# A change to a kernel

A Trainium2 kernel in Tile. Each change is traced through the code before it is run; then its result is given, and at the end why.

## The inputs

From the reference program:

~~~python
D_MODEL = 1024
BATCH = 1
SEQ = 1024
DEPTH = 2
HEAD_DIM = 64
N_A_LAYERS = DEPTH // 2
N_B_LAYERS = DEPTH - N_A_LAYERS
MAIN_W = (3 * D_MODEL) // 4
DIFF_HEADS = MAIN_W // (2 * HEAD_DIM)
DIFF_W = DIFF_HEADS * 2 * HEAD_DIM
SB_HEADS = MAIN_W // HEAD_DIM
SB_W = SB_HEADS * HEAD_DIM
MEM_HEADS = 4
MEM_LEN = 256
MEM_W = D_MODEL - MAIN_W
MEM_HEAD_DIM = MEM_W // MEM_HEADS
MIX_W = DIFF_W + MEM_W
A_IN = 3 * DIFF_W + MEM_W + MIX_W
B_IN = SB_W + MEM_W + MIX_W
ROPE_DIM = HEAD_DIM // 4
ROPE_THETA = 500000.0
BLOCK = 128
EPS = 1e-6
kernel_name = "yoco_diffattn_stickbreak_memory_hybrid"
_drawn_inputs = setup_inputs
def setup_inputs(seed: int = 0) -> dict:
    key = jax.random.key(seed)
    ks = jax.random.split(key, 24)
    nrm = lambda k, shape: jax.random.normal(k, shape, jnp.float32)
    gain = lambda k, shape: 1.0 + 0.02 * nrm(k, shape)
    s_in = D_MODEL ** -0.5
    return {
        "x": nrm(ks[0], (BATCH, SEQ, D_MODEL)),
        "mem": nrm(ks[1], (BATCH, MEM_LEN, D_MODEL)),
        "positions": jnp.broadcast_to(jnp.arange(SEQ, dtype=jnp.int32), (BATCH, SEQ)),
        "a_norm": gain(ks[2], (N_A_LAYERS, D_MODEL)),
        "a_w_in": nrm(ks[3], (N_A_LAYERS, D_MODEL, A_IN)) * s_in,
        "a_q_norm": gain(ks[4], (N_A_LAYERS, HEAD_DIM)),
        "a_k_norm": gain(ks[5], (N_A_LAYERS, HEAD_DIM)),
        "a_lambda_q1": 0.1 * nrm(ks[6], (N_A_LAYERS, HEAD_DIM)),
        "a_lambda_k1": 0.1 * nrm(ks[7], (N_A_LAYERS, HEAD_DIM)),
        "a_lambda_q2": 0.1 * nrm(ks[8], (N_A_LAYERS, HEAD_DIM)),
        "a_lambda_k2": 0.1 * nrm(ks[9], (N_A_LAYERS, HEAD_DIM)),
        "a_subln": gain(ks[10], (N_A_LAYERS, 2 * HEAD_DIM)),
        "a_w_out": nrm(ks[11], (N_A_LAYERS, MIX_W, D_MODEL)) * (MIX_W ** -0.5),
        "kv_norm": gain(ks[12], (D_MODEL,)),
        "w_kv_shared": nrm(ks[13], (D_MODEL, 2 * SB_W)) * s_in,
        "b_norm": gain(ks[14], (N_B_LAYERS, D_MODEL)),
        "b_w_in": nrm(ks[15], (N_B_LAYERS, D_MODEL, B_IN)) * s_in,
        "b_w_out": nrm(ks[16], (N_B_LAYERS, MIX_W, D_MODEL)) * (MIX_W ** -0.5),
        "mem_norm": gain(ks[17], (DEPTH, D_MODEL)),
        "mem_w_kv": nrm(ks[18], (DEPTH, D_MODEL, 2 * MEM_W)) * s_in,
        "mem_q_norm": gain(ks[19], (DEPTH, MEM_HEAD_DIM)),
        "mem_k_norm": gain(ks[20], (DEPTH, MEM_HEAD_DIM)),
    }
def setup_inputs(seed=0):
    import zlib
    import numpy as np
    out = dict(_drawn_inputs(seed))
    spreads = {}
    factors = {'a_norm': 3.328,
     'a_q_norm': 7.348,
     'a_k_norm': 6.316,
     'a_lambda_q1': 5.236,
     'a_lambda_k2': 8.0,
     'a_subln': 6.139,
     'kv_norm': 8.0,
     'b_norm': 8.0,
     'mem_norm': 8.0,
     'mem_q_norm': 8.0,
     'mem_k_norm': 8.0}
    for name, (base, spread) in spreads.items():
        noise = np.random.default_rng([zlib.crc32(name.encode()), seed]).standard_normal(out[name].shape)
        drawn = base * np.exp(spread * noise) if base else spread * noise
        out[name] = __import__('jax').numpy.asarray(drawn.astype(out[name].dtype))
    for name, factor in factors.items():
        out[name] = (out[name] * factor).astype(out[name].dtype)
    return out
~~~

## The kernel

This version passes the check below. Parts that the changes do not touch are left out, as marked.

~~~python
from contextlib import ExitStack
import concourse.bass as bass
import concourse.tile as tile
from concourse import mybir
from concourse._compat import with_exitstack
from concourse.masks import make_identity
F32 = mybir.dt.float32
F32R = mybir.dt.float32r
BF16 = mybir.dt.bfloat16
AF = mybir.ActivationFunctionType
ALU = mybir.AluOpType
AX = mybir.AxisListType
PSUM = bass.MemoryType.PSUM
EPS = 1e-6
LAMBDA_INIT = 0.2
NEG = -1e30
HP = 150
NH = 6
TWO_PI = 6.283185307179586476925286766559
GA, GKV, GB, GM, GS = 0, 8, 16, 24, 40
def _parts(value, bits, n):
    import math
    out = []
    for _ in range(n):
        m, e = math.frexp(value)
        q = math.ldexp(math.floor(m * 2 ** bits), e - bits)
        out.append(q)
        value -= q
        if value <= 0.0:
            break
    return out
@with_exitstack
def trunk(ctx: ExitStack, tc: tile.TileContext, xT, memT, pos, gains, vecs, wA, wAm, wAg, wAo,
          wB, wBm, wBg, wBo, wM, invf, out):
    nc = tc.nc
    P = 128
    V, S, G, T = nc.vector, nc.scalar, nc.gpsimd, nc.tensor
    cst = ctx.enter_context(tc.tile_pool(name="cst", bufs=1))
    hp = ctx.enter_context(tc.tile_pool(name="hp", bufs=2))
    wp = ctx.enter_context(tc.tile_pool(name="wp", bufs=11))
    rawp = ctx.enter_context(tc.tile_pool(name="rawp", bufs=4))
    kp = ctx.enter_context(tc.tile_pool(name="kp", bufs=3))
    vp = ctx.enter_context(tc.tile_pool(name="vp", bufs=3))
    qp = ctx.enter_context(tc.tile_pool(name="qp", bufs=6))
    ep = ctx.enter_context(tc.tile_pool(name="ep", bufs=4))
    wtp = ctx.enter_context(tc.tile_pool(name="wtp", bufs=2))
    wk = ctx.enter_context(tc.tile_pool(name="wk", bufs=2))
    sm = ctx.enter_context(tc.tile_pool(name="sm", bufs=4))
    slp = ctx.enter_context(tc.tile_pool(name="slp", bufs=5))
    drp = ctx.enter_context(tc.tile_pool(name="drp", bufs=1, space=bass.MemoryType.DRAM))
    psc = ctx.enter_context(tc.tile_pool(name="psc", bufs=3, space=PSUM))
    ppj = ctx.enter_context(tc.tile_pool(name="ppj", bufs=2, space=PSUM))
    ptr = ctx.enter_context(tc.tile_pool(name="ptr", bufs=3, space=PSUM))
    y_dr = [drp.tile([2, 8, P, 512], F32, name=f"y_dr{l}") for l in range(2)]
    kv_dr = drp.tile([P, 2, 512], F32, name="kv_dr")
    x1_dr = drp.tile([2, P, 8, 512], F32, name="x1_dr")
    identF = cst.tile([P, P], F32, name="identF")
    make_identity(nc, identF)
    identR = cst.tile([P, P], F32R, name="identR")
    V.tensor_copy(identR, identF)
    maskA = cst.tile([P, 512], BF16, name="maskA")
    V.memset(maskA, 0.0)
    G.affine_select(out=maskA[:, 384:], in_=maskA[:, 384:], pattern=[[-1, P]], compare_op=ALU.is_ge, fill=NEG,
                    base=0, channel_multiplier=1)
    onesD = cst.tile([P, 1], F32, name="onesD")
    V.memset(onesD, 1.0 / 1024.0)
    onesV = cst.tile([P, 1], F32, name="onesV")
    V.memset(onesV, 1.0 / 128.0)
    mhalf = cst.tile([P, 8], F32, name="mhalf")
    V.memset(mhalf, -0.5)
    gn = cst.tile([P, 41], F32, name="gn")
    nc.scalar.dma_start(gn, gains)
    vb = cst.tile([P, 6, 64], F32, name="vb")
    nc.scalar.dma_start(vb, vecs[0:6].partition_broadcast(P))
    V.tensor_scalar(vb[:, 0:6:2, :], vb[:, 0:6:2, :], 0.125, None, ALU.mult)
    pos_i = cst.tile([P, 8], mybir.dt.int32, name="pos_i")
    nc.scalar.dma_start(pos_i, pos)
    def tt(eng, out_, a, b, op):
        eng.tensor_tensor(out_, a, b, op)
    def urgent(off=HP):
        return tc.high_priority(offset=off)
    def rsqrt_pool(t, n):
        with urgent():
            G.tensor_tensor(t, t, mhalf[:, :n], ALU.pow)
    def load_w(src, n, gcols=(), way="pool"):
        raw = rawp.tile([P, 384], F32, name="raw", tag="raw")
        nc.sync.dma_start(raw[:, :n], src)
        w = wp.tile([P, 2, 384], F32R, name="w", tag="w")
        if way == "vector" and gcols:
            for a, b, g in gcols:
                S.activation(w[:, 0, a:b], raw[:, a:b], AF.Copy, scale=g)
                V.scalar_tensor_tensor(w[:, 1, a:b], raw[:, a:b], g, w[:, 0, a:b].bitcast(F32),
                                       ALU.mult, ALU.subtract)
# ... lines 94 to 101 left out
        return w
    def load_packed(src, gbase=None, way="pool"):
        ws = []
        flat = src.rearrange("p k m -> p (k m)")
        for i, k0 in enumerate((0, 3, 6)):
            n = min(3, 8 - k0)
            gc = ()
            if gbase is not None:
                gc = [(j * P, (j + 1) * P, gn[:, gbase + k0 + j:gbase + k0 + j + 1]) for j in range(n)]
            ws.append(load_w(flat[:, k0 * P:(k0 + n) * P], n * P, gc, way))
        return lambda part, kt: ws[kt // 3][:, part, (kt % 3) * P:(kt % 3 + 1) * P]
    r_t = [cst.tile([P, 8], F32, name=f"r_t{l}") for l in range(2)]
    er_t = [cst.tile([P, 8], F32, name=f"er_t{l}") for l in range(2)]
    rb = cst.tile([P, 1024], F32, name="rb")
    def squares(a, x, first):
        if first:
            S.activation(a[:, 0, :], x, AF.Square)
        else:
            S.activation(a[:, 1, :], x, AF.Square)
            tt(V, a[:, 0, :], a[:, 0, :], a[:, 1, :], ALU.add)
    def load_x(src, c, gbase, l, hs, pool, m, st=None):
        st = {} if st is None else st
        def piece(i):
            if i == 0:
                hs[c] = hp.tile([P, 2, 8, 512], F32R, name="h", tag="h")
                if l == 0:
                    st["a"] = ep.tile([P, 2, 512], F32, name="accs", tag="e")
            h = hs[c]
            xs = pool.tile([P, m, 512], F32, name="xs", tag="wT" if pool is wtp else "e")
            nc.sync.dma_start(xs, src[:, m * i:m * i + m, :])
            for j in range(m):
                kt = m * i + j
                if l == 0:
                    squares(st["a"], xs[:, j, :], kt == 0)
                if gbase is None:
                    S.copy(h[:, 0, kt, :], xs[:, j, :])
                    tt(V, h[:, 1, kt, :], xs[:, j, :], h[:, 0, kt, :].bitcast(F32), ALU.subtract)
                else:
                    g = gn[:, gbase + kt:gbase + kt + 1]
                    S.activation(h[:, 0, kt, :], xs[:, j, :], AF.Copy, scale=g)
                    V.scalar_tensor_tensor(h[:, 1, kt, :], xs[:, j, :], g, h[:, 0, kt, :].bitcast(F32),
                                           ALU.mult, ALU.subtract)
        r = r_t[l][:, 4 * c:4 * c + 4]
        def norms():
            ms = ptr.tile([P, 512], F32, name="ms", tag="tr")
            for b in range(4):
                T.matmul(ms[:, b:b + 1], st["a"][:, 0, b * P:(b + 1) * P], onesD, start=True, stop=True)
            V.tensor_scalar(r, ms[:, :4], EPS, None, ALU.add)
            V.tensor_scalar(er_t[l][:, 4 * c:4 * c + 4], r, EPS, None, ALU.mult)
            rsqrt_pool(r, 4)
        def rows():
            t = ptr.tile([P, 512], F32, name="rows", tag="tr")
            for b in range(4):
                T.matmul(t[:, b * P:(b + 1) * P], r[:, b:b + 1].broadcast_to([P, P]), identF,
                         start=True, stop=True)
            S.copy(rb[:, c * 512:(c + 1) * 512], t)
        return [(0, lambda i=i: piece(i)) for i in range(8 // m)], [(40, norms), (880, rows)]
    rope = cst.tile([P, 2, 8, 2, 16], F32, name="rope", tag="tab")
    cg, sg = rope[:, 0], rope[:, 1]
    keep = {}
    def stick_mask():
        m = keep["m"] = cst.tile([P, 1024], BF16, name="stick", tag="tab")
        V.memset(m, 0.0)
        G.affine_select(out=m[:, 896:], in_=m[:, 896:], pattern=[[-1, P]], compare_op=ALU.is_gt, fill=1.0,
                        base=0, channel_multiplier=1)
    def rope_tables():
        tab = ep.tile([P, 12, 64], F32, name="tab", tag="e")
# ... lines 169 to 174 left out
        MAGIC = 12582912.0
        big = TWO_PI * 4096.0
        V.tensor_scalar(m, ang, 1.0 / big, MAGIC, ALU.mult, ALU.add)
        V.tensor_scalar(m, m, MAGIC, None, ALU.subtract)
        for c in _parts(big, 7, 8):
            V.scalar_tensor_tensor(ang, m, -c, ang, ALU.mult, ALU.add)
        V.tensor_scalar(n, ang, 1.0 / TWO_PI, MAGIC, ALU.mult, ALU.add)
        V.tensor_scalar(n, n, MAGIC, None, ALU.subtract)
        for c in _parts(TWO_PI, 11, 4):
            V.scalar_tensor_tensor(ang, n, -c, ang, ALU.mult, ALU.add)
        pi = 3.1415925
        V.tensor_scalar(ang, ang, pi, -pi, ALU.min, ALU.max)
        S.activation(ra, ang, AF.Abs)
        hpi = tab[:, 8, :1]
        V.memset(hpi, TWO_PI / 4.0)
        S.activation(sn, ang, AF.Sin)
        S.activation(cs, ra, AF.Sin, scale=-1.0, bias=hpi)
        sn3 = sn.rearrange("p (b f) -> p b f", f=8)
        cs3 = cs.rearrange("p (b f) -> p b f", f=8)
        nsn = tab[:, 9, :]
        V.tensor_scalar(nsn, sn, -1.0, None, ALU.mult)
        nsn3 = nsn.rearrange("p (b f) -> p b f", f=8)
        for qk in range(2):
            gv = vb[:, qk, :]
            for half in range(2):
                sl = slice(half * 8, half * 8 + 8)
                so = slice(8 - half * 8, 16 - half * 8)
                tt(V, cg[:, :, qk, sl], cs3, gv[:, sl].unsqueeze(1).broadcast_to([P, 8, 8]), ALU.mult)
                tt(V, sg[:, :, qk, sl], nsn3 if half == 0 else sn3,
                   gv[:, so].unsqueeze(1).broadcast_to([P, 8, 8]), ALU.mult)
    nlam = cst.tile([P, 1], F32, name="nlam")
    def lambdas():
        lv = ep.tile([P, 6, 64], F32, name="lv", tag="e")
        nc.scalar.dma_start(lv[:, 0:4, :], vecs[6:10].partition_broadcast(P))
        t = lv[:, 4:6, :]
        d = sm.tile([P, 2], F32, name="ld", tag="ld", bufs=1)
        for i in range(2):
            tt(V, t[:, i, :], lv[:, 2 * i, :], lv[:, 2 * i + 1, :], ALU.mult)
        V.tensor_reduce(d, t, AX.X, ALU.add)
        S.activation(d, d, AF.Exp)
        tt(V, nlam, d[:, 1:2], d[:, 0:1], ALU.subtract)
        V.tensor_scalar(nlam, nlam, LAMBDA_INIT, None, ALU.subtract)
    def new_nat():
        return wk.tile([P, 10, 64], F32R, name="nat", tag="nat", bufs=3)
    def head_rs(ps, ng, er):
        sq = wk.tile([P, 256], F32, name="sq", tag="sq")
        S.activation(sq[:, :ng * 64], ps[:, :ng * 64], AF.Square, scale=0.125)
        ss = sm.tile([P, 4], F32, name="ss", tag="ss")
        V.tensor_reduce(ss[:, :ng], sq[:, :ng * 64].rearrange("p (g d) -> p g d", d=64), AX.X, ALU.add)
        V.tensor_scalar(ss[:, :ng], ss[:, :ng], er, None, ALU.add)
        rsqrt_pool(ss[:, :ng], ng)
        return ss
    def split_qk(A4, scale=None):
        nat = new_nat()
        kd = A4[:, 1, :, :].unsqueeze(2).broadcast_to([P, 2, 2, 64])
        kh = nat[:, 4:8, :].rearrange("p (c e) d -> p c e d", c=2)
        if scale is None:
            S.copy(nat[:, 0:4:3, :], A4[:, 0, :, :])
            S.copy(kh, kd)
        else:
            S.activation(nat[:, 0:4:3, :], A4[:, 0, :, :], AF.Copy, scale=scale)
            S.activation(kh, kd, AF.Copy, scale=scale)
        for i, (lo, hi) in enumerate(((1, 0), (8, 4))):
            o, a, h = nat[:, lo:lo + 2, :], A4[:, i, :, :], nat[:, hi:hi + 4:3, :].bitcast(F32)
            if scale is None:
                tt(G, o, a, h, ALU.subtract)
            else:
                V.scalar_tensor_tensor(o, a, scale, h, ALU.mult, ALU.subtract)
        return nat
    C512, C384, C256 = 648, 489, 327
    def mixed(main, fill):
        r = []
        tm, tf = sum(c for c, _ in main) or 1, sum(c for c, _ in fill) or 1
        i = j = 0
        dm = df = 0.0
        while i < len(main) or j < len(fill):
            if j >= len(fill) or (i < len(main) and dm / tm <= df / tf):
                r.append(main[i])
                i, dm = i + 1, dm + main[i][0]
            else:
                r.append(fill[j])
                j, df = j + 1, df + fill[j][0]
        return r
    def merge(main, fill):
        for _, f in mixed(main, fill):
            f()
    def mm3(o, a, b, first, last):
        T.matmul(o, a[0], b[0], start=first, stop=False)
        T.matmul(o, a[0], b[1], start=False, stop=False)
        T.matmul(o, a[1], b[0], start=False, stop=last)
    def P_chunks(u, b, hs):
        st = {}
        def go(kt):
            if kt == 0:
                st["ps"] = ppj.tile([P, 512], F32, name="pq", tag="pj")
            h, tok, w = hs[b // 4], slice((b % 4) * P, (b % 4 + 1) * P), u.ws[kt]
            mm3(st["ps"][:, :u.n], (h[:, 0, kt, tok], h[:, 1, kt, tok]), (w[:, 0, :u.n], w[:, 1, :u.n]),
                kt == 0, kt == 7)
            if kt == 7:
                u.evac(b, st["ps"])
        c = C384 if u.n == 384 else C256
        return [(c, lambda kt=kt: go(kt)) for kt in range(8)]
    def first_P(u, hs):
        st = []
        def go(kt):
            if kt == 0:
                st.extend(psc.tile([P, 512], F32, name="pq0", tag="sc") for _ in range(3))
                st.append(ptr.tile([P, 512], F32, name="pq0", tag="tr"))
            for b in range(4):
                h, tok, w = hs[0], slice(b * P, (b + 1) * P), u.ws[kt]
                mm3(st[b][:, :u.n], (h[:, 0, kt, tok], h[:, 1, kt, tok]), (w[:, 0, :u.n], w[:, 1, :u.n]),
                    kt == 0, kt == 7)
        def ev(b):
            u.evac(b, st[b])
        return [(4 * C384, lambda kt=kt: go(kt)) for kt in range(8)], [(0, lambda b=b: ev(b)) for b in range(4)]
    silu = {}
    def gate_chunks(l, t, wf, hs, c):
        st = {}
        def go(kt):
            if kt == 0:
                st["ps"] = ppj.tile([P, 512], F32, name="pg", tag="pj")
            f, h, ps = wf[t], hs[c], st["ps"]
            mm3(ps, (f(0, kt), f(1, kt)), (h[:, 0, kt, :], h[:, 1, kt, :]), kt == 0, kt == 7)
            if kt < 7:
                return
            tok = slice(c * 512, c * 512 + 512)
            sl = silu[(l, t, c)] = slp.tile([P, 512], F32, name="sl", tag="sl")
            if l == 0:
                tt(V, sl, ps, rb[:, tok], ALU.mult)
                S.activation(ps, sl, AF.Abs)
                S.activation(ps, ps, AF.Tanh, scale=0.5)
                for o in (0, 256):
                    e = wk.tile([P, 256], F32, name="ge", tag="tmp")
                    G.tensor_scalar(e, sl[:, o:o + 256], 0.0, None, ALU.min)
                    S.activation(e, e, AF.Exp)
                    V.scalar_tensor_tensor(e, ps[:, o:o + 256], 1.0, e, ALU.add, ALU.mult)
                    V.scalar_tensor_tensor(sl[:, o:o + 256], e, 0.5, sl[:, o:o + 256], ALU.mult, ALU.mult)
            else:
                tt(V, sl, ps, rb[:, tok], ALU.mult)
                S.activation(ps, sl, AF.Sigmoid)
                tt(V, sl, sl, ps, ALU.mult)
        return [(C512, lambda kt=kt: go(kt)) for kt in range(8)]
    def silu_cols(l, t, c):
        return silu[(l, t, c // 2)][:, c % 2 * 256:c % 2 * 256 + 256]
    def T_chunks(u, b):
        def keys():
            nat = u.nat[b]
            t = ptr.tile([P, 512], F32, name="ta", tag="tr")
            for i in range(3):
                T.transpose(t.bitcast(F32R)[:, i * P:(i + 1) * P], nat[:, 4 + 2 * i:6 + 2 * i, :], identR)
            o = (b % 4) * P
            with urgent():
                S.copy(u.k[b // 4][:, :, o:o + P], t[:, :384].rearrange("p (g t) -> p g t", g=3))
        def queries():
            nat = u.nat.pop(b)
            t = ptr.tile([P, 512], F32, name="tb", tag="tr")
            for i in range(2):
                T.transpose(t.bitcast(F32R)[:, i * P:(i + 1) * P], nat[:, 2 * i:2 * i + 2, :], identR)
            q = qp.tile([P, 2, P], F32R, name="q", tag="q")
            with urgent():
                S.copy(q, t[:, :256].rearrange("p (g t) -> p g t", g=2))
            u.q[b] = q
        return [(400, keys), (400, queries)]
    def pieces_of(b):
        L = (b + 1) * P
        return [(o, min(512, L - o)) for o in range(0, L, 512)]
    def scores(u, c, b, i):
        o, n = pieces_of(b)[i]
        rows = slice(64 * c, 64 * c + 64)
        q, k = u.q[b], u.k[i]
        sc = psc.tile([P, 512], F32, name="sc", tag="sc")
        m = max(n, 256)
        T.matmul(sc[:, :m], q[:, c, :], k[:, c, :m], start=True, stop=False)
        T.matmul(sc[:, :m], q[rows, c, :], k[rows, 2, :m], start=False, stop=True)
        return sc[:, :n]
    def scores_cost(n):
        return 2 * 0.4245 * max(n, 256) + 30
    def to_wT(w, nk, wT, qo, k0=0):
        t = ptr.tile([P, 512], F32, name="tw", tag="tr")
        for j in range(nk):
            T.transpose(t[:, j * P:(j + 1) * P], w[:, j * P:(j + 1) * P], identF)
        t3 = t[:, :nk * P].rearrange("p (k q) -> p k q", k=nk)
        hi = wT[:, 0, k0:k0 + nk, qo:qo + P]
        with urgent():
            S.copy(hi, t3)
            tt(V, wT[:, 1, k0:k0 + nk, qo:qo + P], t3, hi.bitcast(F32), ALU.subtract)
    def new_wT(n):
        return [wtp.tile([P, 2, 4, 256], F32R, name="wT", tag="wT") for _ in range(n)]
    def causal_wT(u, b, key):
        cc = b // 2
        ng = (2 * cc + 2 + 3) // 4
        def go(g):
            if b % 2 == 0 and g == 0:
                u.wT = new_wT(ng)
                k = 2 * cc + 1
                G.memset(u.wT[k // 4][:, :, k % 4, 0:P].bitcast(F32), 0.0)
            n = min(4, b + 1 - 4 * g)
            to_wT(u.w[key][:, g * 512:g * 512 + n * P], n, u.wT[g], (b % 2) * P)
            if g == (b + 4) // 4 - 1:
                u.w.pop(key)
        return [(109 * min(4, b + 1 - 4 * g), lambda g=g: go(g)) for g in range((b + 4) // 4)]
    def store_y(l, t, c, y):
        nc.sync.dma_start(y_dr[l][c // 2, t, :, (c % 2) * 256:(c % 2) * 256 + 256], y)
    splits = {}
    def y_split(l, c):
        if (l, c) not in splits:
            splits[(l, c)] = hp.tile([P, 2, 8, 512], F32R, name="yh", tag="h")
        return splits[(l, c)]
    def halves(l, t, c, P0, P1):
        tmp = wk.tile([P, 256], F32, name="tmp", tag="tmp")
        y = wk.tile([P, 256], F32, name="y", tag="y")
        S.copy(tmp[0:64, :], P0[64:128, :])
        S.copy(tmp[64:128, :], P1[0:64, :])
        tt(V, y[0:64, :], P0[0:64, :], tmp[0:64, :], ALU.add)
        tt(V, y[64:128, :], P1[64:128, :], tmp[64:128, :], ALU.add)
        tt(G, y, y, silu_cols(l, t, c), ALU.mult)
        yh = y_split(l, c // 2)
        o = slice(c % 2 * 256, c % 2 * 256 + 256)
        S.copy(yh[:, 0, t, o], y)
        tt(G, yh[:, 1, t, o], y, yh[:, 0, t, o].bitcast(F32), ALU.subtract)
    rmem = cst.tile([P, 2], F32, name="rmem")
    ermem = cst.tile([P, 2], F32, name="ermem")
    class MemUnit:
        n = 256
        def __init__(self, l):
            self.l = l
            self.nat, self.q, self.w = {}, {}, {}
        def kv_products(self, banks):
            l = self.l
            st = {}
            def go(kt):
                if kt == 0:
                    pool, tag = banks
                    st["ps"] = [pool.tile([P, 512], F32, name="pm", tag=tag) for _ in range(2)]
                    if l == 0:
                        st["acc"] = wk.tile([P, 256], F32, name="accm", tag="y")
                x = rawp.tile([P, 384], F32, name="raw", tag="raw")[:, :256]
                nc.sync.dma_start(x, memT[:, kt, :])
                g = gn[:, GM + 8 * l + kt:GM + 8 * l + kt + 1]
                hm = wp.tile([P, 2, 384], F32R, name="hm", tag="w")
                S.activation(hm[:, 0, :256], x, AF.Copy, scale=g)
                V.scalar_tensor_tensor(hm[:, 1, :256], x, g, hm[:, 0, :256].bitcast(F32),
                                       ALU.mult, ALU.subtract)
                if l == 0:
                    acc = st["acc"]
                    S.activation(acc if kt == 0 else x, x, AF.Square)
                    if kt:
                        tt(V, acc, acc, x, ALU.add)
                ws = [load_w(wM[l, :, kt, 256 * i:256 * i + 256], 256, way="vector") for i in range(2)]
                for mb in range(2):
                    tok = slice(mb * P, mb * P + P)
                    for i in range(2):
                        mm3(st["ps"][mb][:, 256 * i:256 * i + 256], (hm[:, 0, tok], hm[:, 1, tok]),
                            (ws[i][:, 0, :256], ws[i][:, 1, :256]),
                            kt == 0 and i == 0, kt == 7 and i == 1)
            def take():
                if l == 0:
                    ms = ptr.tile([P, 512], F32, name="ms", tag="tr")
                    for b in range(2):
                        T.matmul(ms[:, b:b + 1], st["acc"][:, b * P:(b + 1) * P], onesD, start=True, stop=True)
                    V.tensor_scalar(rmem, ms[:, :2], EPS, None, ALU.add)
                    V.tensor_scalar(ermem, rmem, EPS, None, ALU.mult)
                    rsqrt_pool(rmem, 2)
                self.kv = []
                for mb in range(2):
                    raw = slp.tile([P, 512], F32, name="kvp", tag="sl")
# ... lines 441 to 445 left out
        def kv_chunks(self):
            l = self.l
            st = {}
            def stats():
                self.km = kp.tile([P, 6, 256], F32R, name="km", tag="k")
                self.vm = vp.tile([P, 2, 4, 2, 64], F32R, name="vm", tag="v")
                st["nat"] = []
                for mb in range(2):
                    ps = self.kv[mb]
                    if l == 1:
                        ps = slp.tile([P, 512], F32, name="kvm", tag="sl")
# ... lines 457 to 462 left out
                    v3 = ps[:, 256:512].rearrange("p (g d) -> p g d", d=64)
                    S.activation(self.vm[:, mb, :, 0, :], v3, AF.Copy, scale=r)
                    V.scalar_tensor_tensor(self.vm[:, mb, :, 1, :], v3, r, self.vm[:, mb, :, 0, :].bitcast(F32),
                                           ALU.mult, ALU.subtract)
                    st["nat"].append(A3)
            def prep(mb, i):
                A3 = st["nat"][mb][:, 2 * i:2 * i + 2, :]
                nat = st["t", mb, i] = new_nat()
                S.copy(nat[:, 0:4, :].rearrange("p (h e) d -> p h e d", e=2),
                       A3.unsqueeze(2).broadcast_to([P, 2, 2, 64]))
                tt(V, nat[:, 4:6, :], A3, nat[:, 0:4:2, :].bitcast(F32), ALU.subtract)
            def turn(mb, i):
                nat = st["t", mb, i]
                ta = ptr.tile([P, 512], F32, name="ta", tag="tr")
                for h in range(3):
                    T.transpose(ta.bitcast(F32R)[:, h * P:(h + 1) * P], nat[:, 2 * h:2 * h + 2, :], identR)
                m = slice(mb * P, mb * P + P)
                S.copy(self.km[:, 2 * i:2 * i + 2, m], ta[:, :256].rearrange("p (g t) -> p g t", g=2))
                S.copy(self.km[:, 4 + i, m], ta[:, 256:384])
# ... lines 482 to 484 left out
        def evac(self, b, ps):
            l = self.l
            rs = head_rs(ps, 4, er_t[l][:, b:b + 1])
            A = wk.tile([P, 256], F32, name="A", tag="A")
# ... lines 489 to 499 left out
        def T(self, b):
            def go():
                nat = self.nat.pop(b)
                ta = ptr.tile([P, 512], F32, name="ta", tag="tr")
                for h in range(4):
                    T.transpose(ta.bitcast(F32R)[:, h * P:(h + 1) * P], nat[:, 2 * h:2 * h + 2, :], identR)
                q = [qp.tile([P, 2, P], F32R, name="q", tag="q") for _ in range(2)]
                for i in range(2):
                    S.copy(q[i], ta[:, 256 * i:256 * i + 256].rearrange("p (g t) -> p g t", g=2))
                self.q[b] = q
            return [(224, go)]
        def S(self, b):
            st = {}
            def go(i):
                if i == 0:
                    st["e"] = ep.tile([P, 1032], F32, name="e", tag="e")
                    st["l"] = sm.tile([P, 4], F32, name="ls", tag="ls")
                sc = psc.tile([P, 512], F32, name="sc", tag="sc")
                q, km = self.q[b], self.km
                rows = slice(64 * i, 64 * i + 64)
                for j in range(2):
                    o = sc[:, j * 256:(j + 1) * 256]
                    T.matmul(o, q[j][:, i, :], km[:, 2 * j + i, :], start=True, stop=False)
                    T.matmul(o, q[j][rows, i, :], km[rows, 4 + j, :], start=False, stop=True)
                nm = sm.tile([P, 2], F32, name="nm", tag="nm")
                V.tensor_reduce(nm, sc.rearrange("p (h m) -> p h m", h=2), AX.X, ALU.max, negate=True)
                e, ls = st["e"][:, 512 * i:512 * i + 512], st["l"][:, 2 * i:2 * i + 2]
                for j in range(2):
                    sl = slice(j * 256, (j + 1) * 256)
                    S.activation(e[:, sl], sc[:, sl], AF.Exp, bias=nm[:, j:j + 1], accum_out=ls[:, j:j + 1])
                V.reciprocal(ls, ls)
                for j in range(2):
                    sl = slice(j * 256, (j + 1) * 256)
                    with urgent():
                        G.tensor_scalar(e[:, sl], e[:, sl], ls[:, j:j + 1], 0.0, ALU.mult, ALU.add)
                if i == 1:
                    self.q.pop(b)
                    self.w[b] = st["e"]
            return [(440, lambda i=i: go(i)) for i in range(2)]
        def W(self, b):
            def go(i):
                if b % 2 == 0 and i == 0:
                    self.wT = new_wT(2)
                to_wT(self.w[b][:, i * 512:(i + 1) * 512], 4, self.wT[i], (b % 2) * P)
                if i == 1:
                    self.w.pop(b)
            def av(i):
                t = ptr.tile([P, 512], F32, name="av", tag="tr")
                for h in range(2):
                    o = t[:, h * 256:(h + 1) * 256]
                    for kb in range(2):
                        st = self.vm[:, kb, 2 * i + h, :, :]
                        wt = self.wT[h][:, :, 2 * i + kb, :]
                        T.matmul(o, st, wt[:, 0, :], start=(kb == 0), stop=False)
                        T.matmul(o, st, wt[:, 1, :], start=False, stop=(kb == 1))
                halves(self.l, 6 + i, b // 2, t[:, 0:256], t[:, 256:512])
            r = [(436, lambda i=i: go(i)) for i in range(2)]
            return r, ([(872, lambda i=i: av(i)) for i in range(2)] if b % 2 else []), []
    class DiffUnit:
        n = 384
        def __init__(self, h):
            self.h = h
            self.k, self.v, self.nat, self.q, self.w, self.l2 = [], [], {}, {}, {}, {}
        def evac(self, b, ps):
            if b % 4 == 0:
                self.k.append(kp.tile([P, 3, 512], F32R, name="k", tag="k"))
                self.v.append(vp.tile([P, 4, 2, P], F32R, name="v", tag="v"))
            r = r_t[0][:, b:b + 1]
            rs = head_rs(ps, 4, er_t[0][:, b:b + 1])
            A = wk.tile([P, 256], F32, name="A", tag="A")
            B = wk.tile([P, 64], F32, name="B", tag="B", bufs=1)
# ... lines 571 to 582 left out
            v = self.v[b // 4][:, b % 4, :, :]
            S.activation(v[:, 0, :], ps[:, 256:384], AF.Copy, scale=r)
            V.scalar_tensor_tensor(v[:, 1, :], ps[:, 256:384], r, v[:, 0, :].bitcast(F32),
                                   ALU.mult, ALU.subtract)
# ... lines 587 to 589 left out
        def T(self, b):
            return T_chunks(self, b)
        def S(self, b):
            L = (b + 1) * P
# ... lines 594 to 596 left out
            def go(c, i):
                if c == 0 and i == 0:
                    if b % 2 == 0:
                        self.l2[b // 2] = sm.tile([P, 2], F32, name="l2", tag="l2")
                    st["l"] = sm.tile([P, 2, 2], F32, name="lsd", tag="ls")
                if i == 0:
                    st["m"] = sm.tile([P, 2], F32, name="nmd", tag="nm")
                    st["sc"] = []
                sc = scores(self, c, b, i)
                st["sc"].append(sc)
                nm, n = st["m"], ps[i][1]
                if i < len(ps) - 1:
                    V.reduce_max(nm[:, 1:2], sc, AX.X)
                    return
                V.tensor_tensor_reduce(sc, sc, maskA[:, 512 - n:], 1.0, NEG, ALU.add, ALU.max, nm[:, 0:1])
                V.tensor_scalar(nm[:, 0:1], nm[:, 0:1], nm[:, 1:2] if two else -1.0, -1.0 if two else None,
                                ALU.max if two else ALU.mult, ALU.mult if two else ALU.bypass)
                e = ep.tile([P, 1032], F32, name="e", tag="e")
                st["e"].append(e)
                for j, (o, n) in enumerate(ps):
                    S.activation(e[:, o:o + n], st["sc"][j], AF.Exp, bias=nm[:, 0:1],
                                 accum_out=st["l"][:, j, c:c + 1])
                if c == 0:
# ... lines 620 to 624 left out
                rat = sm.tile([P, 1], F32, name="rat", tag="rat")
# ... lines 626 to 632 left out
        def W(self, b):
# ... lines 634 to 638 left out
            def av(k0, k1):
                if k0 == 0:
                    st["av"] = ptr.tile([P, 512], F32, name="av", tag="tr")
# ... lines 642 to 650 left out
                sq = wk.tile([P, 256], F32, name="sqo", tag="sq")
                S.activation(sq, o, AF.Square)
                og = wk.tile([P, 256], F32, name="og", tag="tmp")
                V.scalar_tensor_tensor(og, o, gn[:, GS:GS + 1], silu_cols(0, self.h, c), ALU.mult, ALU.mult)
                st["sq"], st["og"] = sq, og
            def fin1():
                sp = ptr.tile([P, 512], F32, name="st", tag="tr")
                for j in range(2):
                    T.matmul(sp[:, j:j + 1], st["sq"][:, j * P:(j + 1) * P], onesV, start=True, stop=True)
                rr = sm.tile([P, 2], F32, name="rr", tag="rr")
                tt(V, rr, sp[:, :2], self.l2.pop(c), ALU.add)
                rsqrt_pool(rr, 2)
                st["rr"] = rr
            def fin2():
                bc = ptr.tile([P, 512], F32, name="bc", tag="tr")
                for j in range(2):
                    T.matmul(bc[:, j * P:(j + 1) * P], st["rr"][:, j:j + 1].broadcast_to([P, P]), identF,
                             start=True, stop=True)
                y = wk.tile([P, 256], F32, name="y", tag="y")
                V.scalar_tensor_tensor(y, st["og"], 1.0 - LAMBDA_INIT, bc[:, :256], ALU.mult, ALU.mult)
                store_y(0, self.h, c, y)
            return (r, [(654, lambda k=k: av(k, k + 2)) for k in range(0, b + 1, 2)], [(20, fin1), (440, fin2)])
    class StickUnit:
        n = 384
        def __init__(self, h):
            self.h = h
            self.k, self.v, self.nat, self.q, self.w = [], [], {}, {}, {}
        def evac(self, b, ps):
            if b % 4 == 0:
                self.k.append(kp.tile([P, 3, 512], F32R, name="k", tag="k"))
                self.v.append(vp.tile([P, 4, 4, 64], F32R, name="v", tag="v"))
            r = r_t[1][:, b:b + 1]
            self.nat[b] = split_qk(ps[:, :256].rearrange("p (a c d) -> p a c d", a=2, c=2), r)
            v = self.v[b // 4][:, b % 4, :, :]
            pv = ps[:, 256:384].rearrange("p (c d) -> p c d", c=2)
            S.activation(v[:, 0:4:3, :], pv, AF.Copy, scale=r)
            V.scalar_tensor_tensor(v[:, 1:3, :], pv, r, v[:, 0:4:3, :].bitcast(F32), ALU.mult, ALU.subtract)
        def T(self, b):
            return T_chunks(self, b)
        def S(self, bc):
            b, c = bc
            L = (b + 1) * P
            ps = pieces_of(b)
            st = {}
            def go(i):
                if i == 0:
                    st["b"] = ep.tile([P, 1032], F32, name="be", tag="e")
                    st["u"] = ep.tile([P, 1032], F32, name="u", tag="e")
                be, u = st["b"], st["u"]
                o, n = ps[i]
                sc = scores(self, c, b, i)
                S.activation(u[:, o:o + n], sc, AF.Sigmoid, scale=-0.125)
                S.activation(be[:, o:o + n], sc, AF.Sigmoid, scale=0.125)
                if i < len(ps) - 1:
                    return
# ... lines 706 to 716 left out
        def W(self, bc):
# ... lines 718 to 722 left out
            def av(k0, k1):
                if c == 0 and k0 == 0:
                    self.avt = wk.tile([P, 256], F32, name="avt", tag="tmp")
                if k0 == 0:
                    self.avp = ptr.tile([P, 512], F32, name="av", tag="tr")
# ... lines 728 to 735 left out
                if c == 0:
                    self.y = wk.tile([P, 256], F32, name="y", tag="y")
                tmp = self.avt
                lo, hi = (slice(0, 64), slice(64, 128))
                d, s_ = (lo, hi) if c == 0 else (hi, lo)
                S.copy(tmp[d, :], o[s_, :])
                tt(V, self.y[d, :], o[d, :], tmp[d, :], ALU.add)
                if c == 1:
                    tt(G, self.y, self.y, silu_cols(1, self.h, cc), ALU.mult)
                    store_y(1, self.h, cc, self.y)
            return r, [(436, lambda k=k: av(k, k + 2)) for k in range(0, b + 1, 2)], []
    def out_proj(l, c, wo):
        st = {}
        x1_st[c] = st
        def load(t):
            yh = y_split(l, c)
            ys = vp.tile([P, 2, 512], F32, name="ys", tag="v")
            nc.sync.dma_start(ys, y_dr[l][c, t:t + 2].rearrange("t p n -> p t n"))
            S.copy(yh[:, 0, t:t + 2, :], ys)
            tt(V, yh[:, 1, t:t + 2, :], ys, yh[:, 0, t:t + 2, :].bitcast(F32), ALU.subtract)
        def go(m, i):
            if i == 0:
                st["f", m] = load_packed(wo[m], way="vector")
                st["ps", m] = ppj.tile([P, 512], F32, name="po", tag="pj")
                if m % 2 == 0:
                    st["res"] = vp.tile([P, 2, 512], F32, name="res", tag="v")
# ... lines 762 to 764 left out
            if i == 7:
                res = st["res"][:, m % 2, :]
                tt(V, res, ps, res, ALU.add)
                if l == 0:
                    if m == 0:
                        st["a"] = kp.tile([P, 2, 512], F32, name="accs", tag="k")
# ... lines 771 to 777 left out
    def spread(a, b):
        return [x for i in range(len(a)) for x in [a[i]] + b[i * len(b) // len(a):(i + 1) * len(b) // len(a)]]
    def plan(l, mem, hs):
        wq, wg, wm = (wA, wAg, wAm) if l == 0 else (wB, wBg, wBm)
        gl = None if l == 0 else GB
        gm = () if l == 0 else [(0, 256, GB)]
        gh = () if l == 0 else [(0, 128, GB), (128, 384, GKV)]
        U = DiffUnit if l == 0 else StickUnit
        groups = [U(h) for h in range(NH)] + [mem]
        wf, fills, ts, ss = {}, {}, {}, {}
        def add(d, n, items):
            d.setdefault(n, []).extend(items)
        def load_gate(t):
            return [(0, lambda: wf.__setitem__(t, load_packed(wg[t], gl)))]
        def load_u(u, ways=("pool",) * 8):
            u.ws = [None] * 8
            src, n, gb = (wm, 256, gm) if u is mem else (wq[u.h], 384, gh)
            def go(kt):
                gc = [(a, b, gn[:, g + kt:g + kt + 1]) for a, b, g in gb]
                u.ws[kt] = load_w(src[:, kt, :], n, gc, ways[kt])
            return [(0, lambda kt=kt: go(kt)) for kt in range(8)]
        def gates(t):
            return gate_chunks(l, t, wf, hs, 0) + gate_chunks(l, t, wf, hs, 1)
        for g, u in enumerate(groups):
            t = 6 if u is mem else u.h
            for b in range(8):
                n = 8 * g + b
                s = n - 3
                early = l == 0 and n < 4
                if g == 0:
                    if b == 0:
                        if l == 0:
                            a, e = first_P(u, hs)
                            s0, s1 = start0(u, wq[0], a, load_gate(0))
                            gs = gates(0)
                            add(fills, 0, s0 + e + gs[:8])
                            add(fills, 1, gs[8:13] + s1 + gs[13:])
                        else:
                            first[l] = load_u(u, ("vector", "vector", "vector", "pool") * 2)
                            add(fills, s, load_gate(0))
                    if l == 1 and b == 3:
                        add(fills, s, gates(0))
                elif b == 0:
                    gs = gates(t)
                    if u is mem:
                        a, (p, e) = mem.kv_chunks()
                        turned = p[:2] + e[:1] + p[2:3] + e[1:2] + p[3:] + e[2:]
                        if l == 0:
                            kv = mem.kv_products((ppj, "pj"))
                            add(fills, s, kv[:4] + spread(kv[4:], load_u(u)))
                            add(fills, s + 1, a + load_gate(6) + gs[:8] + turned + gs[8:])
                        else:
                            add(fills, s - 1, a)
                            add(fills, s, spread(spread(gs, turned), load_u(u)))
                    else:
                        add(fills, s, spread(gs, load_u(u)))
                elif b == 4 and u is mem:
                    add(fills, s, load_gate(7) + gates(7))
                if not early:
                    add(fills, s, P_chunks(u, b, hs))
                if b == 5 and g + 1 < len(groups) - (l == 0):
                    add(fills, s, load_gate(6 if groups[g + 1] is mem else groups[g + 1].h))
                add(ts, 1 + n // 2 if early else n - 1, u.T(b))
                if isinstance(u, StickUnit):
                    if b % 2:
                        add(ss, n, [(u, (b - 1, 0)), (u, (b, 0))])
                        add(ss, n + 1, [(u, (b - 1, 1)), (u, (b, 1))])
                else:
                    add(ss, 2 + n // 2 if early else n, [(u, b)])
        return fills, ts, ss
    def start0(u, wq, products, more):
        pieces, stats = load_x(xT[0], 0, GA, 0, hs0, ep, 2)
        pieces1, stats1 = load_x(xT[1], 1, GA, 0, hs0, wtp, 4)
        u.ws = []
        def w(kt):
            u.ws.append(load_w(wq[:, kt, :], 384))
        r = [(0, rope_tables)]
        for kt in range(8):
            if kt % 2 == 0:
                r.append(pieces[kt // 2])
            r.append((0, lambda kt=kt: w(kt)))
            r.append(products[kt])
        return r + more + pieces1 + stats + [(0, lambdas)], stats1
    first = {}
    def run_layer(l, mem, planned, early, tail):
        fills, ts, ss = planned
        fins = []
        lag = 2 - l
        for n in range(min(fills), max(ss) + lag + 2):
            main = list(early.get(n, []))
            ws, avs = [], []
            nf = []
            for u, a in ss.get(n - lag, []):
                r, av, fin = u.W(a)
                ws.append(r)
                avs.append(av)
                nf += fin
            sc = [u.S(a) for u, a in ss.get(n, [])]
            T_ = ts.get(n, [])
            flat = lambda x: [z for y in x for z in y]
            if l == 0:
                sc = flat(sc)
                main += flat(ws) + fins[:1] + T_ + sc[:2] + flat(avs) + sc[2:] + fins[1:]
            else:
                order = (ws[:1] + [T_] + sc[:1] + ws[1:2] + sc[1:2] + avs + sc[2:] + ws[2:])
                main += flat(order)
            fins = nf
            merge(main, fills.get(n, []) + tail.get(n, []))
        for _, f in fins:
            f()
    x1_st = {}
    hs0, hs1 = [None, None], [None, None]
    mems = [MemUnit(0), MemUnit(1)]
    NS = 8 * (NH + 1)
    def ends(l, wo):
        load0, go0 = out_proj(l, 0, wo)
        load1, go1 = out_proj(l, 1, wo)
        tail = {NS - 5: load0, NS - 3: go0[0:6] + go0[8:14], NS - 2: go0[6:8] + go0[14:24],
                NS - 1: go0[24:36], NS: load1 + go0[36:48], NS + 1: go0[48:56]}
        return tail, go0[56:], go1
    tail, go0, go1 = ends(0, wAo)
    run_layer(0, mems[0], plan(0, mems[0], hs0), {}, tail)
    planned = plan(1, mems[1], hs1)
    kv = mems[1].kv_products((psc, "sc"))
    p0, s0 = load_x(x1_dr[0], 0, None, 1, hs1, ep, 2, x1_st[0])
    p1, s1 = load_x(x1_dr[1], 1, None, 1, hs1, ep, 2, x1_st[1])
    rest = p0 + go1[:24] + s0[:1] + go1[24:32] + s0[1:] + go1[32:57] + first[1] + go1[57:]
    merge(kv, go0 + rest[:-8])
    merge([], rest[-8:])
    merge([], p1)
    stick_mask()
    tail, go0, go1 = ends(1, wBo)
    run_layer(1, mems[1], planned, {-1: s1[:1], 0: s1[1:]}, tail)
    merge([], go0 + go1)
def _layout(inputs):
    import numpy as np
    f = {k: np.asarray(v) for k, v in inputs.items()}
    c = np.ascontiguousarray
    def kt(w):
        return w.reshape(8, 128, -1).transpose(1, 0, 2)
    def mt(w):
        return c(w.reshape(8, 128, 8, 128).transpose(2, 1, 0, 3))
    a = {}
    x = f["x"][0]
    a["xT"] = c(x.reshape(2, 512, 8, 128).transpose(0, 3, 2, 1))
    a["memT"] = c(kt(f["mem"][0].T))
    a["pos"] = c(f["positions"][0].reshape(8, 128).T)
    cols = [f["a_norm"][0], f["kv_norm"], f["b_norm"][0], f["mem_norm"][0], f["mem_norm"][1]]
    a["gains"] = c(np.concatenate([v.reshape(8, 128).T for v in cols] + [f["a_subln"][0][:, None]], axis=1))
    a["vecs"] = c(np.stack([f["a_q_norm"][0], f["a_k_norm"][0], f["mem_q_norm"][0], f["mem_k_norm"][0],
                            f["mem_q_norm"][1], f["mem_k_norm"][1], f["a_lambda_q1"][0],
                            f["a_lambda_k1"][0], f["a_lambda_q2"][0], f["a_lambda_k2"][0]]))
    w = f["a_w_in"][0]
    heads = []
    for h in range(6):
        s = [w[:, o + k * 384 + h * 64:o + k * 384 + h * 64 + 64] for o in (0, 768) for k in (0, 1)]
        heads.append(kt(np.concatenate(s + [w[:, 1536 + h * 128:1536 + h * 128 + 128]], axis=1)))
    a["wA"] = c(np.stack(heads))
    a["wAm"] = c(kt(w[:, 2304:2560]))
    a["wAg"] = mt(w[:, 2560:3584])
    a["wAo"] = mt(f["a_w_out"][0])
    w, s = f["b_w_in"][0], f["w_kv_shared"]
    heads = []
    for h in range(6):
        o = slice(h * 128, h * 128 + 128)
        heads.append(kt(np.concatenate([w[:, :768][:, o], s[:, :768][:, o], s[:, 768:][:, o]], axis=1)))
    a["wB"] = c(np.stack(heads))
    a["wBm"] = c(kt(w[:, 768:1024]))
    a["wBg"] = mt(w[:, 1024:2048])
    a["wBo"] = mt(f["b_w_out"][0])
    a["wM"] = c(np.stack([kt(f["mem_w_kv"][l]) for l in range(2)]))
    a["invf"] = (np.float32(500000.0) ** (-np.arange(0, 16, 2, dtype=np.float32) / np.float32(16))).astype(np.float32)
    return a
_INS = ["xT", "memT", "pos", "gains", "vecs", "wA", "wAm", "wAg", "wAo", "wB", "wBm", "wBg", "wBo", "wM", "invf"]
def kernel(**inputs):
    import numpy as _np
    import concourse.bacc as _bacc
    import concourse.tile as _tile
    from concourse import mybir as _mybir
    from concourse.bass_utils import run_bass_kernel_spmd as _run
    lay = _layout(inputs)
    nc = _bacc.Bacc("TRN2", target_bir_lowering=False, num_devices=1)
    arrays, args = {}, []
    for name in _INS:
        a = lay[name]
        arrays[f"in_{name}_dram"] = a
        args.append(nc.dram_tensor(f"in_{name}_dram", a.shape, _mybir.dt.from_np(a.dtype), kind="ExternalInput").ap())
    args.append(nc.dram_tensor("out_0_dram", (2, 8, 128, 512), _mybir.dt.from_np(_np.dtype("float32")), kind="ExternalOutput").ap())
    with _tile.TileContext(nc, schedule_with_timeline_sim=True) as tc:
        with tc.manual_schedule(engines={_mybir.EngineType.PE}):
            trunk(tc, *args)
    r = _run(nc, [arrays], core_ids=[0])
    o = r.results[0]["out_0_dram"]
    return _np.ascontiguousarray(o.transpose(0, 3, 1, 2).reshape(1, 1024, 1024))
~~~

## The check

Each version is built for the chip and then run in the instruction-level simulator with its race detector on. The run must end, and the outputs must be finite and agree with the reference within bounds. A version can fail by a data race, a semaphore race, a deadlock, NaN or inf, wrong values, a read of memory that it has not written, or a refusal by the build. The simulator fills memory that was never written with NaN and refuses most reads of bytes that still belong to an earlier tile. Tile gives a tile its slot at its first write; tiles of one tag take their slots in the order in which the code first writes them, while other ready work may be reordered; a deadlock over slots is found when the kernel is built.

## Change 1, to the kernel above

~~~diff
--- before.py
+++ after.py
@@ -301,14 +301,16 @@
             sl = silu[(l, t, c)] = slp.tile([P, 512], F32, name="sl", tag="sl")
             if l == 0:
                 tt(V, sl, ps, rb[:, tok], ALU.mult)
-                S.activation(ps, sl, AF.Abs)
-                S.activation(ps, ps, AF.Tanh, scale=0.5)
                 for o in (0, 256):
+                    g = sl[:, o:o + 256]
+                    a = wk.tile([P, 256], F32, name="ga", tag="tmp")
                     e = wk.tile([P, 256], F32, name="ge", tag="tmp")
-                    G.tensor_scalar(e, sl[:, o:o + 256], 0.0, None, ALU.min)
+                    S.activation(a, g, AF.Abs)
+                    G.tensor_scalar(e, g, 0.0, None, ALU.min)
+                    S.activation(a, a, AF.Tanh, scale=0.5)
                     S.activation(e, e, AF.Exp)
-                    V.scalar_tensor_tensor(e, ps[:, o:o + 256], 1.0, e, ALU.add, ALU.mult)
-                    V.scalar_tensor_tensor(sl[:, o:o + 256], e, 0.5, sl[:, o:o + 256], ALU.mult, ALU.mult)
+                    V.scalar_tensor_tensor(e, a, 1.0, e, ALU.add, ALU.mult)
+                    V.scalar_tensor_tensor(g, e, 0.5, g, ALU.mult, ALU.mult)
             else:
                 tt(V, sl, ps, rb[:, tok], ALU.mult)
                 S.activation(ps, sl, AF.Sigmoid)
@@ -877,7 +879,8 @@
             flat = lambda x: [z for y in x for z in y]
             if l == 0:
                 sc = flat(sc)
-                main += flat(ws) + fins[:1] + T_ + sc[:2] + flat(avs) + sc[2:] + fins[1:]
+                ws, avs = flat(ws), flat(avs)
+                main += fins[:1] + ws + T_ + sc[:2] + avs + fins[1:] + sc[2:]
             else:
                 order = (ws[:1] + [T_] + sc[:1] + ws[1:2] + sc[1:2] + avs + sc[2:] + ws[2:])
                 main += flat(order)
~~~

### Trace

1. The hunks in order.
 - Hunk 1, `gate_chunks`, `l == 0`: `|x|` and tanh move out of the PSUM tile `ps` (pool `ppj`, tag "pj") into a new SBUF tile `ga` [128,256] F32, pool `wk`, tag "tmp", 2 slots. Each half now takes two "tmp" tiles, `ga` and `ge`; `g` is a view of `sl`.
 - Hunk 2, `run_layer`, `l == 0`: `fins[:1]` moves ahead of `ws`, and `fins[1:]` moves ahead of `sc[2:]`. This touches the `ptr` tag "tr" (3 slots), `rr`, `y`, and the release of `og` (tag "tmp").

2. Values in hunk 1. `tt(V, sl, ps, rb[:, tok], ALU.mult)` writes all 512 columns of `sl`. For o=0 and o=256, `a` = |g| is full width, `e` = min(g,0), then `a` = tanh(a/2), `e` = exp(e), `e` = (a+1)·e, and g = (e·0.5)·g. The old code did the same on `ps[:, o:o + 256]`. For x≥0, (tanh(x/2)+1)/2 is sigmoid(x); for x<0 the exp factor makes it sigmoid(x). The formula is identical, and every byte of `a` and `e` is written before it is read.

3. Operand legality. `S.activation(a, g, AF.Abs)` goes SBUF to SBUF. `G.tensor_scalar(e, g, ...)` touches SBUF only, so GpSimd never meets PSUM. The vector op reads `a` and `e`, both [128,256] at partition 0. The Python names `g` and `a` are local to `go`, and no later line of it reads an outer `g` or `a`. These close.

4. PSUM. `ps` is now last read by the multiply with `rb`, so the "pj" slot is released earlier than before. No ACT write into that bank remains for layer 0. Tile tracks the remaining read against the next matmul; the wait for that reader stays, while the waits for the removed accesses go with them. `rb` comes from `rows`: in group 0, `s1` (norms and rows of c=1) still precedes `gs[13:]`, which holds the c=1 end.

5. Do two live tiles under a 2-slot tag make a cycle by themselves? Half 0: `a0` takes slot 0, `e0` slot 1. `a0` is released by `V.scalar_tensor_tensor(e, a, ...)`, `e0` by the next line. `a1` and `e1` then follow. Neither release needs a further "tmp" tile, so gates alone proceed.

6. Another layer-0 holder, the one in the DiffUnits, is `og = wk.tile([P, 256], F32, name="og", tag="tmp")`, which lives from the end of `av` until `fin2` in the next trip of n. Can `e` be stuck on an `og` whose release depends on something after `e`?
 Timing for lag 2, DiffUnit g≥1: b=1 is scored at n=8g+1, W at 8g+3, `fin2` at 8g+4; c=1 has W at 8g+5, `fin2` at 8g+6; c=2 at 8g+7 and 8g+8; c=3 at 8g+9 and 8g+10. Gates of the next group, when it is a DiffUnit, are filled at n=8(g+1)-3=8g+5.
 Middle trip n=13: `og(c1)` of group 1 may be written before a gate ends. Then `a` takes the other slot and `e` waits for `og(c1)`, which `fin2` releases at n=14.

7. What must run between that `e` and `fin2`? The tensor queue is hand ordered: at n=14, `fins[:1]`, `ws` of b=4, `T_`, `sc[:2]`, then `fin2` (b=4 brings no new c). `fin1` needs `sq` and `l2`; `fin2` needs `rr`, a "tr" slot, and "y". The visible lines of none of these name "tmp". The gate's matmul bank is already free by step 4. T of a block runs two trips after its product evacuation, by which time `fin2` is issued. The other engines are not manually ordered, so a waiting `e` need not hold back `fin2`'s vector work. The chain ends at `fin2`; no cycle.

8. First trip with overlap, n=5. Early blocks put b=0,1 in ss[2] and b=2,3 in ss[3], so W(0),W(1) run at n=4 and W(2),W(3) at n=5. At n=5 `og(c0)` is live, `av` of c=1 writes `og(c1)`, and only then comes `fin2(c0)`. Gates of group 1 are also filled at n=5.
 - Gate before `og(c1)`: `a` takes the free slot, `e` waits for `fin2(c0)`, and `og(c1)` waits behind the gate's tiles. `og(c1)` may keep its `av` bank, one "tr" slot of 3. `fin2(c0)` needs a "tr" slot for `bc`; the other two are held by short-lived transposes released by copies, with no "tmp" involved. So `bc` is placed, `y` is written, `og(c0)` is released, and the chain drains.
 - Gate after `og(c1)`: both slots are `og`s; `a` gets the first after `fin2(c0)`, `e` the second after `fin2(c1)` at n=6. W(4) at n=6 adds no `og` ahead of it. This also drains.

9. Does the accumulated delay reach another tag? An unfinished gate keeps its `sl` (tag "sl", 5 slots). Its readers are the `og`s of its own group, n=11 for group 1, well after n=6. Group t keeps two and the next group two: four. At n=45 and 46 `kvp` takes two more in `take`, partly left out; those are read by `stats`, which the fill at n=46 places before `gs`. The sixth request therefore waits on `stats`, not on `og`.

10. Trip n=46, gates(6): `fins[:1] + ws + T_ + sc[:2]` precede `fin2` of h=5 c=1. `e` may wait for that `fin2`; the fills between are `turned` chunks, whose printed lines use "nat" and "tr", and the first c=1 matmul chunks of gates(6), which use "pj". The deciding lines of `stats` and `evac` are partly left out and not guessed.

11. Last gates(7), n=49: `og(c3)` of h=5 is written there, its `fin2` is at n=50. Mem `halves` first asks for "tmp" at n=51 (W of b=1). `fin2` at n=50 follows only mem scores of `sc[:2]`, so `og(c3)` is released before then, and the gate tiles after it.

12. Hunk 2, dependence order. `fin1` at the head of n+1 reads `st["sq"]`, set by the previous trip's `av`; `self.l2.pop(c)` takes the tile made in S two trips or more earlier. `fin2` still follows `fin1`, and its `rr` waits through Tile. With `fins=[]` both slices are empty. The flattened `ws` and `avs` are used only in the `l == 0` branch. All items of the list occur once.

13. Does `fin1` at the head starve for a "tr" slot? The prior `av` bank may wait on `og`'s slot, but `og`'s blockers are gates (no tensor work left) or an older `fin2`, already issued or, at n=5, placed with two other banks available. `fin1`'s bank is freed by `tt(V, rr, ...)`. Open question answered: it gets one.

14. Finite and ordering. exp takes arguments ≤0, tanh is bounded, and no uninitialised byte is read. No manual semaphore is altered; all new accesses are whole Tile tiles, tracked.

15. Weighing. The riskiest new access is the first write of `ge` while `ga` and an `og` hold both "tmp" slots; `V.scalar_tensor_tensor(y, st["og"], ...)` in `fin2` releases the latter with no printed "tmp" dependence in front of it. The left-out evacuation lines are the remaining uncertainty. The forecast is that it passes.

Verdict before the run: it passes the check (chance of passing: 80 in 100).

### Result

The version passed the check.

## Why change 1 passed

A near version read memory that it had not written, or went out of bounds:

~~~text
RuntimeError: Attempt to read data for sbuf tensor k_662 (id: 93) accessed memory that's partially uninitialized
~~~

From that version to this one:

~~~diff
--- before.py
+++ after.py
@@ -881,5 +881,5 @@
                 sc = flat(sc)
                 ws, avs = flat(ws), flat(avs)
-                main += (fins[:1] + ws + sc[:2] + avs + fins[1:] + sc[2:] + T_) if n > 3 else (fins[:1] + ws + T_ + sc[:2] + avs + fins[1:] + sc[2:])
+                main += fins[:1] + ws + T_ + sc[:2] + avs + fins[1:] + sc[2:]
             else:
                 order = (ws[:1] + [T_] + sc[:1] + ws[1:2] + sc[1:2] + avs + sc[2:] + ws[2:])
~~~

The change keeps `T_` ahead of `sc[:2]`, and that order matters because `scores` reads more keys than the block needs. With `m = max(n, 256)`, a last piece of n=128 still reads `k[:, c, :m]`, 256 columns, although `sc[:, :n]` is all that is returned. This happens for b=0 and b=4 of a group. The second 128 columns belong to block b+1, and its `keys` copy writes them at `o = (b % 4) * P`, 128.

In layer 0, outside the early blocks, `add(ts, ... n - 1, u.T(b))` puts T of block b+1 in the same trip as S of block b. At n=4 of group 0, S(4) has pieces (0,512) and (512,128); T(4) ran in trip 3, and T(5) is in trip 4's `T_`. The passing line `main += fins[:1] + ws + T_ + sc[:2] + avs + fins[1:] + sc[2:]` writes columns 128:256 first.

The near version put `T_` last for `n > 3`, so those columns were read unwritten: "sbuf tensor k_662 ... partially uninitialized". The tensor is named, the block is not; S(4) is the likely first reader. The rule comes from the code and the message. The old line also had `T_` before `sc[:2]`.

Hunk 1's "tmp" tiles cause no slot deadlock, as this build shows; that a waiting `ge` is freed through `fin2` is read from the code.

On a chip. No chip run of this version is shown, and a pass in the simulator leaves that open.

The trace in hindsight. Steps 5 to 8 decided it, by closing slot cycles on "tmp". The risk exposed by the near version was missed: step 12 checked `fins`, `ws` and `avs` but not `T_` against the 256-column key read, and step 14's "no uninitialised byte is read" was asserted without that test; the passing run bears it out. Step 14's "all new accesses are whole Tile tiles" is false of `g`, a half view of `sl`; Tile tracks that access too, so the conclusion stands.

Step 11 is false: "follows only mem scores of `sc[:2]`". At n=50, `fins[:1]`, `ws` of the memory unit's b=0 and `T_` also precede `fin2`; their printed lines ask for no "tmp", so its conclusion stands.

Step 9's "waits on `stats`, not on `og`" is unproven: `sl` of h=5, c=0 is last read by `og(c1)` at n=45 and may free first. Its "n=45 and 46" for `kvp` is also false: `add(fills, s, kv[:4] + spread(kv[4:], load_u(u)))` puts all of `kv` at n=45. Steps 9 and 10 lean on left-out `take`, `stats` and `evac`. The build settles the slot doubts.

To carry over. When a scheduling list is reordered, check each matmul's full read width, padding included, against the trip that writes those columns: here a 128-key piece reads 256, so the next block's `keys` must come before `sc`.
